# A change to a kernel

A Trainium2 kernel in Tile for eight cores. Each change is traced through the code before it is run; then its result is given, and at the end why.

## The inputs

From the reference program:

~~~python
D_MODEL = 1024
BATCH = 1
SEQ = 256
DEPTH = 2
N_HEADS = 16
HEAD_DIM = D_MODEL // N_HEADS
Q_BLOCK = 128
MOBA_BLOCK = 256
MOBA_TOPK = 3
N_BUCKETS = 32
MAX_DISTANCE = 128
D_FF = 2816
N_EXPERTS = 8
TOP_K = 2
D_FF_EXPERT = 3584
N_DENSE = (DEPTH + 1) // 2
N_MOE = DEPTH // 2
RMS_EPS = 1e-6
NEG_BIG = -1e30
kernel_name = 'hybrid_stickbreak_moba_moe_block'
_drawn_inputs = setup_float32
def setup_float32(seed: int = 0) -> dict:
    key = jax.random.key(0)
    ks = jax.random.split(key, 14)
    nrm = lambda k, shape, fan_in: jax.random.normal(k, shape, jnp.float32) * fan_in ** -0.5
    x = jax.random.normal(ks[0], (BATCH, SEQ, D_MODEL), jnp.float32)
    w_qkv = nrm(ks[1], (DEPTH, D_MODEL, 3 * D_MODEL), D_MODEL)
    w_o = nrm(ks[2], (DEPTH, D_MODEL, D_MODEL), D_MODEL)
    mixer_norm = 1.0 + 0.02 * jax.random.normal(ks[3], (DEPTH, D_MODEL), jnp.float32)
    ffn_norm = 1.0 + 0.02 * jax.random.normal(ks[4], (DEPTH, D_MODEL), jnp.float32)
    rel_bias = 0.5 * jax.random.normal(ks[5], (N_BUCKETS, N_HEADS), jnp.float32)
    w1 = nrm(ks[6], (N_DENSE, D_MODEL, D_FF), D_MODEL)
    w3 = nrm(ks[7], (N_DENSE, D_MODEL, D_FF), D_MODEL)
    w2 = nrm(ks[8], (N_DENSE, D_FF, D_MODEL), D_FF)
    router = nrm(ks[9], (N_MOE, D_MODEL, N_EXPERTS), D_MODEL)
    e_w1 = nrm(ks[10], (N_MOE, N_EXPERTS, D_MODEL, D_FF_EXPERT), D_MODEL)
    e_w3 = nrm(ks[11], (N_MOE, N_EXPERTS, D_MODEL, D_FF_EXPERT), D_MODEL)
    e_w2 = nrm(ks[12], (N_MOE, N_EXPERTS, D_FF_EXPERT, D_MODEL), D_FF_EXPERT)
    final_norm = 1.0 + 0.02 * jax.random.normal(ks[13], (D_MODEL,), jnp.float32)
    return {'x': x, 'w_qkv': w_qkv, 'w_o': w_o, 'mixer_norm': mixer_norm,
            'ffn_norm': ffn_norm, 'rel_bias': rel_bias, 'w1': w1, 'w3': w3, 'w2': w2,
            'router': router, 'e_w1': e_w1, 'e_w3': e_w3, 'e_w2': e_w2,
            'final_norm': final_norm}
def setup_float32(seed=0):
    import zlib
    import numpy as np
    out = dict(_drawn_inputs(seed))
    spreads = {}
    factors = {}
    for name, (base, spread) in spreads.items():
        noise = np.random.default_rng([zlib.crc32(name.encode()), seed]).standard_normal(out[name].shape)
        drawn = base * np.exp(spread * noise) if base else spread * noise
        out[name] = __import__('jax').numpy.asarray(drawn.astype(out[name].dtype))
    for name, factor in factors.items():
        out[name] = (out[name] * factor).astype(out[name].dtype)
    return out
def setup_inputs():
    return {k: jnp.asarray(v).astype(jnp.bfloat16) for k, v in setup_float32(0).items()}
~~~

## The kernel

This version passes the check below. Lines that stand in the diff are not repeated here, as marked.

~~~python
# ... lines 1 to 3 stand in the diff
from concourse import mybir
BF = mybir.dt.bfloat16
F32 = mybir.dt.float32
ACT = mybir.ActivationFunctionType
ALU = mybir.AluOpType
AX = mybir.AxisListType
CORES = ("core_a", "core_b", "hbm")
GROUPS = [list(range(8))]
# ... lines 12 to 18 stand in the diff
        "rel_bias": (None, CORES),
        "w1": (None, None, CORES),
        "w3": (None, None, CORES),
        "w2": (None, CORES, None),
        "router": (None, CORES, None),
        "e_w1": (None, CORES, None, None),
        "e_w3": (None, CORES, None, None),
        "e_w2": (None, CORES, None, None),
    }
def bucket_np(dist):
    n = np.maximum(dist, 0)
    nf = np.maximum(n, 1).astype(np.float32)
# ... lines 31 to 77 stand in the diff
    lrow_d = nc.dram_tensor("lrow", [2, 384], BF)
    pid = nc.sync.partition_id()
    ppid = nc.gpsimd.partition_id()
# ... lines 81 to 87 stand in the diff
    early = tc.alloc_tile_pool(name="early", bufs=1)
    def psum(shape=(128, 512), dt=F32):
        return ps.tile(list(shape), dt, name="pst", tag="pst")
    def mm(o, lhsT, rhs, start, stop, **kw):
        return PE.matmul(o, lhsT=lhsT, rhs=rhs, start=start, stop=stop, skip_group_check=True, **kw)
    prefetch = []
    def load(out, in_):
        i = SP.dma_start(out=out, in_=in_)
        if len(prefetch) >= OUTSTANDING:
            tc.add_manual_dep(i.ins, prefetch[-OUTSTANDING].ins.name, mybir.DependencyInfo(mybir.DependencyClass.Sync, mybir.DependencyReason.DATA), reason="prefetch depth")
        prefetch.append(i)
        return i
    with tc.manual_schedule():
        wz = main.tile([128, 512], BF, name="wz")
        DV.memset(wz[:], 0.0)
# ... lines 103 to 114 stand in the diff
            t = early.tile([128, 8, 3, 128], BF, name=f"wqkv{l}")[:] if l == 0 else l1w[:, :, 0:384].rearrange("p r (c f) -> p r c f", c=3)
            src = ins["w_qkv"][l].rearrange("(r p) (c f) -> p r c f", p=128, c=3)
            wq.append((t, src))
        def load_qkv(l, ld, hf=1):
            for c3 in range(3):
# ... lines 120 to 149 stand in the diff
                ld(out=wo[l][:, hf * 4:hf * 4 + 4, :], in_=ins["w_o"][l, hf * 512:(hf + 1) * 512].rearrange("(r p) n -> p r n", p=128))
        load_wo(0, load)
        w1 = early.tile([128, 8, 352], BF, name="w1")
        w3 = early.tile([128, 8, 352], BF, name="w3")
        w2 = early.tile([128, 3, 1024], BF, name="w2")
        for t, nm in ((w1, "w1"), (w3, "w3")):
            for r in range(0, 8, 2):
                load(out=t[:, r:r + 2, :], in_=ins[nm][0, r * 128:(r + 2) * 128].rearrange("(r p) f -> p r f", p=128))
# ... lines 158 to 166 stand in the diff
        PIECES = ((0, 640), (640, 768), (1408, 640), (2048, 768), (2816, 768))
        def load_up(i, q):
            a, w = PIECES[q]
            t = big.tile([128, 8, w], BF, name=f"ew{i}_{q}", tag=f"ew{i}_{q}")
            for r in range(8):
                load(out=t[:, r, 0:w], in_=ins[f"e_w{i}"][0, 0, r * 128:(r + 1) * 128, a:a + w])
            for f in range(a // 128, (a + w) // 128):
                ew[i, f] = t[:, :, f * 128 - a:f * 128 - a + 128]
        def load_down(h, f0, n, pool, tag):
            t = pool.tile([128, n, 512], BF, name=f"ew2_{h}_{f0}", tag=tag)
            for f in range(f0, f0 + n, 2):
                load(out=t[:, f - f0:f - f0 + 2, :],
                     in_=ins["e_w2"][0, 0, f * 128:(f + 2) * 128, h * 512:(h + 1) * 512].rearrange("(r p) f -> p r f", p=128))
            for f in range(f0, f0 + n):
                ew[2, h, f] = t[:, f - f0, :]
        for q in range(5):
            load_up(1, q)
            if q < 4:
                load_up(3, q)
        tiny = main.tile([128, 1], BF, name="tiny")
        def table(f):
            AC.activation(tiny[:], wz[:, 0:1], f)
        def warm(n):
            t = psum()
            for _ in range(n):
                mm(t[:], wz[:, 0:128], wz[:], True, True)
        def rsqrt_eps(dst, src):
# ... lines 194 to 209 stand in the diff
        def qkv(l, hT, rs, dg):
            w = wq[l][0]
            qT = work.tile([128, 256], BF, name="qT", tag="qT", bufs=1)
            kT = work.tile([128, 256], BF, name="kT", tag="kT", bufs=1)
            v = work.tile([128, 2, 128], BF, name="v", tag="v", bufs=1)
            ts = []
            for c3 in range(2):
                t = psum()
                for r in range(8):
                    mm(t[:, 0:256], w[:, r, c3, :], hT(r), r == 0, r == 7)
                ts.append(t)
            rb = rstd_bcast(dg)
            for c3, dst, sc in ((0, qT, 0.125), (1, kT, 1.0)):
                DV.scalar_tensor_tensor(out=dst[:], in0=ts[c3][:, 0:256], scalar=sc, in1=rb[:], op0=ALU.mult, op1=ALU.mult)
            def values():
                for j in range(2):
                    t = psum()
                    for r in range(8):
# ... lines 228 to 248 stand in the diff
            send = main.tile([128, 256], BF, name=f"s{name}")
            DV.scalar_tensor_tensor(out=send[:], in0=acc(), scalar=g, in1=hrg[:], op0=ALU.mult, op1=ALU.add)
# ... lines 251 to 264 stand in the diff
            return ms[:]
        table(ACT.Softplus)
        warm(10)
        ms0 = main.tile([128, 2], F32, name="ms0")
        gm0f = main.tile([128, 8], F32, name="gm0f")
# ... lines 270 to 285 stand in the diff
            z = psum()
            mm(z[:, 0:128], ident, cst("mask_t"), True, False)
            mm(z[:, 256:384], ident, cst("mask_t"), False, False)
            zs.append(z)
        values()
        for h in range(2):
            z = zs[h]
            hp = slice(h * 64, h * 64 + 64)
# ... lines 294 to 308 stand in the diff
            sps.append(sp)
# ... lines 310 to 316 stand in the diff
            wt = work.tile([128, 384], BF, name="wt", tag="p75", bufs=4)
            AC.activation(wt[:], zs[h][:, 0:384], ACT.Exp)
            hp = slice(h * 64, h * 64 + 64)
            mm(ot[hp, 0:256], v[:, 0, hp], wt[:, 0:256], True, False)
# ... lines 321 to 328 stand in the diff
            t = psum([128, 512], BF)
            PE.transpose(t[:, 0:128], x_ch[:, j, :], ident)
            DV.tensor_copy(h_r[:, j * 128:(j + 1) * 128], t[:, 0:128])
        gchf = main.tile([128, 3], F32, name="gchf")
        DV.tensor_copy(gchf[:], gch[:])
        warm(6)
        def wo_T(l, oall):
            t = psum()
            for r in range(8):
# ... lines 338 to 350 stand in the diff
        warm(7)
        rs, dg = rstd_diag(ms_of(msx1))
        hid = early.tile([128, 3, 256], BF, name="hid")
        for m in range(3):
            mw = 128 if m < 2 else 96
            ab = []
            for w in (w1, w3):
                t = psum()
                for r in range(8):
                    mm(t[0:mw, 0:256], w[:, r, m * 128:m * 128 + mw], hg1[:, r, :], r == 0, r == 7)
                ab.append(t)
            if m == 0:
                rb = rstd_bcast(dg)
            a = work.tile([128, 256], F32, name="a", tag="f1")
# ... lines 365 to 395 stand in the diff
        for h in range(2):
            z = psum()
            mm(z[:, 0:128], cst("flip"), tb[:, h, 128:256], True, False)
            mm(z[:, 128:384], cst("flip"), tb[:, h, :], False, False)
            zs.append(z)
        warm(7)
        rs, dg = rstd_diag(ms_of(msx2))
        qT, kT, v, values = qkv(1, lambda r: hg2[:, r, :], rs, dg)
        values()
        for h in range(2):
            z = zs[h]
            hp = slice(h * 64, h * 64 + 64)
            mm(z[:, 0:128], qT[hp, 0:128], kT[hp, 0:128], False, False)
            mm(z[:, 128:384], qT[hp, 128:256], kT[hp, :], False, True)
        mxs, pss, sms, dgs, pts = [], [], [], [], []
        for h in range(2):
            z = zs[h]
            mx = work.tile([128, 2], F32, name="mx", tag="mx")
            DV.tensor_reduce(mx[:, 0:1], z[:, 0:128], axis=AX.X, op=ALU.max, negate=True)
            DV.tensor_reduce(mx[:, 1:2], z[:, 128:384], axis=AX.X, op=ALU.max, negate=True)
            p = work.tile([128, 384], BF, name="p", tag="p75", bufs=4)
            sm = work.tile([128, 2], F32, name="sm", tag="sm")
            AC.activation(p[:, 0:128], z[:, 0:128], ACT.Exp, bias=mx[:, 0:1], accum_out=sm[:, 0:1])
# ... lines 419 to 440 stand in the diff
            mm(ot[hp, 0:256], v[:, 0, hp], pt[:, 0:256], True, False)
# ... lines 442 to 452 stand in the diff
        small = main.tile([128, 2, 9], F32, name="small")
        send3 = main.tile([128, 2, 128], BF, name="send3")
        t = psum()
        for j in range(2):
            mm(t[:, j * 8:j * 8 + 8], h_r3[:, j * 128:(j + 1) * 128], rtg[:], True, True)
        DV.tensor_copy(small[:, :, 0:8], t[:, 0:16].rearrange("p (j e) -> p j e", j=2))
        partial_ms(h_r3, small[:, :, 8])
        ht = psum()
        for j in range(2):
# ... lines 462 to 490 stand in the diff
        rs3 = main.tile([128, 2], F32, name="rs3")
        rsqrt_eps(rs3, red[:, :, 8])
        top = main.tile([128, 2, 8], F32, name="top")
        for j in range(2):
            DV.max(top[:, j, :], red[:, j, 0:8])
        le8 = main.tile([128, 2, 8], F32, name="le8")
        le = main.tile([128, 2], F32, name="le")
        for j in range(2):
            DV.tensor_tensor(out=le8[:, j, :], in0=red[:, j, 0:8], in1=eoh[:], op=ALU.mult)
        DV.tensor_reduce(le[:], le8[:], axis=AX.X, op=ALU.add)
        sel = main.tile([128, 2], F32, name="sel")
        DV.tensor_tensor(out=sel[:], in0=le[:], in1=top[:, :, 1], op=ALU.is_ge)
        selb = main.tile([128, 2], BF, name="selb")
# ... lines 504 to 517 stand in the diff
            for j in range(2):
                mm(t[:, 0:C], hg3[:, r, j, :], P[:, j, :], j == 0, j == 1)
            if r % 2 == 0:
                DV.tensor_copy(xe[:, r, :], t[:, 0:C])
            else:
                AC.copy(xe[:, r, :], t[:, 0:C])
        def gates():
            dl = main.tile([128, 2], F32, name="dl")
            DV.tensor_tensor(out=dl[:], in0=top[:, :, 0], in1=top[:, :, 1], op=ALU.add)
            DV.scalar_tensor_tensor(out=dl[:], in0=le[:], scalar=2.0, in1=dl[:], op0=ALU.mult, op1=ALU.subtract)
            DV.tensor_tensor(out=dl[:], in0=dl[:], in1=rs3[:], op=ALU.mult)
            gate = main.tile([128, 2], F32, name="gate")
            AC.activation(gate[:], dl[:], ACT.Tanh, scale=0.5)
            DV.tensor_scalar(gate[:], gate[:], 0.5, 0.5, op0=ALU.mult, op1=ALU.add)
# ... lines 532 to 540 stand in the diff
            for i in (1, 3):
                t = psum()
                for r in range(8):
                    mm(t[:, 0:C], ew[i, f][:, r, :], xe[:, r, :], r == 0, r == 7)
                ab.append(t)
            s = work.tile([128, C], BF, name="es", tag="es")
            AC.activation(s[:], ab[0][:, 0:C], ACT.Silu)
            DV.tensor_tensor(out=hidall[:, f, :], in0=ab[1][:, 0:C], in1=s[:], op=ALU.mult)
        for f in range(28):
            up(f)
        S = main.tile([C, 2, 128], BF, name="S")
        t = psum([128, 1024], BF)
        for j in range(2):
            PE.transpose(t[0:C, j * 128:(j + 1) * 128], PG[:, j, :], ident)
        for j in range(2):
            DV.tensor_copy(rows(S)[:, j], by_rank(t[0:C, 0:256])[:, j])
# ... lines 557 to 562 stand in the diff
        ft = psum()
# ... lines 564 to 569 stand in the diff
                for c in range(c0, c0 + n):
                    mm(y[:, c, 0:C], ew[2, c // 4, f][:, c % 4 * 128:c % 4 * 128 + 128], hidall[:, f, :], f == 0 and c == c0, f == 27)
        def piece(k):
            c0, n = PCS[k]
            w, hn = n * 128, n // 2
            ybT = work.tile([128, 4, C], BF, name="ybT", tag="ybT")
            DV.tensor_copy(ybT[:, 0:hn, :], y[:, c0:c0 + hn, 0:C])
            AC.copy(ybT[:, hn:n, :], y[:, c0 + hn:c0 + n, 0:C])
            yield
            t = psum([128, 1024], BF)
            for c in range(n):
                PE.transpose(t[0:C, c * 128:(c + 1) * 128], ybT[:, c, :], ident)
            yb = work.tile([C, 512], BF, name="yb", tag="yb")
            DV.tensor_copy(yb[:, 0:w // 2], t[0:C, 0:w // 2])
            AC.copy(yb[:, w // 2:w], t[0:C, w // 2:w])
            yield
            zs = zsend[:, 2 * c0 * 128:2 * (c0 + n) * 128]
            za = zall[:, 2 * c0 * 128:2 * (c0 + n) * 128]
            for j in range(2):
                t = psum()
                mm(t[:, 0:w], ident, zres[:, j, c0 * 128:c0 * 128 + w], True, False)
                mm(t[:, 0:w], S[:, j, :], yb[:, 0:w], False, True)
                if j == 0:
# ... lines 593 to 599 stand in the diff
            k = (0, 0, 1, 2)[g]
            c0, n = PCS[k]
            za = zall[:, 2 * c0 * 128:2 * (c0 + n) * 128].rearrange("p (j c) -> p j c", j=2)
            c = g * 256 - c0 * 128
            for j in range(2):
                mm(ft[g * 32:g * 32 + 32, 0:256], cb[:, a0 + 16 - 16 * j:a0 + 48 - 16 * j], za[:, j, c:c + 256], j == 0, j == 1, tile_position=(0, g * 32))
        down(0, 0, 28)
        p0 = piece(0)
        next(p0)
        down(1, 0, 10)
        next(p0)
        down(1, 10, 20)
        next(p0)
        down(1, 20, 28)
        p1 = piece(1)
        next(p1)
        down(2, 0, 10)
        next(p1)
        down(2, 10, 20)
        next(p1)
        down(2, 20, 28)
        p2 = piece(2)
        for _ in range(3):
            next(p2)
        warm(8)
        for g in range(4):
            total(g)
        fms = main.tile([128, 1], F32, name="fms")
# ... lines 628 to 639 stand in the diff
    late.release()
    big.release()
    rot.release()
    work.release()
    ps2.release()
    ps.release()
    main.release()
~~~

## The check

Each version is built for the chip and then run in the instruction-level simulator with its race detector on. The run must end, and the outputs must be finite and agree with the reference within bounds. A version can fail by a data race, a semaphore race, a deadlock, NaN or inf, wrong values, a read of memory that it has not written, or a refusal by the build. The simulator fills memory that was never written with NaN and refuses most reads of bytes that still belong to an earlier tile. Tile gives a tile its slot at its first write; tiles of one tag take their slots in the order in which the code first writes them, while other ready work may be reordered; a deadlock over slots is found when the kernel is built.

## Change 1, to the kernel above

~~~diff
--- before.py
+++ after.py
@@ -1,3 +1,4 @@
+import contextlib
 import numpy as np
 import ml_dtypes
 import concourse.bass as bass
@@ -12,7 +13,7 @@
 NEG = -1e30
 EPS = 1e-6
 C = 96
-OUTSTANDING = 4
+OUTSTANDING = 5
 def input_shard_spec():
     return {
         "w_o": (None, None, CORES),
@@ -31,47 +32,36 @@
     large = 16 + (np.log(nf / np.float32(16)) / np.float32(np.log(128 / 16)) * np.float32(16)).astype(np.int32)
     large = np.minimum(large, 31)
     return np.where(n < 16, n, large)
-def const_bf16():
+def consts():
     i = np.arange(128)
     ident = np.eye(128)
     mask_t = np.where(i[:, None] >= i[None, :], NEG, 0.0)
     ntri = np.where(i[:, None] >= i[None, :], -1.0, 0.0)
-    nones = -np.ones((128, 128))
     prefix = np.where(i[:, None] < i[None, :], 1.0, 0.0)
-    ones = np.ones((128, 128))
+    iota = np.broadcast_to(i[None, :], (128, 128))
+    pair = (i[:, None] % 32 == i[None, :] % 32).astype(float)
     rsum = np.where(i[:, None] % 16 == i[None, :] - 16, 1.0, 0.0)[:, 0:48]
+    parts = dict(ident=ident, mask_t=mask_t, ntri=ntri, flip=ident[::-1], prefix=prefix, iota=iota, pair=pair, rsum=rsum)
+    off, cols, at = {}, [], 0
+    for k, v in parts.items():
+        off[k] = (at, v.shape[1])
+        at += v.shape[1]
+        cols.append(v)
     d = np.arange(384) - 128
-    oh = np.zeros((128, 384))
+    oh = np.zeros((33, 384))
     b = bucket_np(d)
     for m in range(384):
         if d[m] < 0:
             oh[32, m] = NEG
         else:
             oh[b[m], m] = 1.0
-    parts = dict(ident=ident, flip=ident[::-1], mask_t=mask_t, ntri=ntri, nones=nones, prefix=prefix, ones=ones, rsum=rsum, oh=oh[:, ::-1])
-    off, cols, at = {}, [], 0
-    for k, v in parts.items():
-        off[k] = (at, v.shape[1])
-        at += v.shape[1]
-        cols.append(v)
-    return np.concatenate(cols, 1).astype(ml_dtypes.bfloat16), off
-def const_f32():
-    i = np.arange(128)
-    ident = np.eye(128)
-    ones = np.ones((128, 128))
-    iota = np.broadcast_to(i[None, :], (128, 128))
-    pair = (i[:, None] % 32 == i[None, :] % 32).astype(float)
-    return np.concatenate([ident, ones, iota, pair], 1).astype(np.float32)
+    return np.concatenate(cols, 1).astype(ml_dtypes.bfloat16), off, oh[:, ::-1].astype(ml_dtypes.bfloat16)
 def kernel(tc, ins, outs):
     nc = tc.nc
     out = outs[0]
-    cb_np, off = const_bf16()
-    cf_np = const_f32()
+    cb_np, off, oh_np = consts()
     cb_d = nc.inline_tensor(cb_np, name="cb")
-    cf_d = nc.inline_tensor(cf_np, name="cf")
-    esel_np = np.zeros((128, 15 * 128))
-    esel_np[:, 7 * 128:8 * 128] = np.eye(128)
-    esel_d = nc.inline_tensor(esel_np.astype(ml_dtypes.bfloat16), name="esel")
+    oh_d = nc.inline_tensor(oh_np, name="oh")
     eoh_np = np.zeros((128, 15))
     eoh_np[:, 7] = 1.0
     eoh_d = nc.inline_tensor(eoh_np.astype(np.float32), name="eoh")
@@ -81,7 +71,7 @@
     SP, PL, DV, AC, PE = nc.sync, nc.gpsimd, nc.vector, nc.scalar, nc.tensor
     main = tc.alloc_tile_pool(name="main", bufs=1)
     work = tc.alloc_tile_pool(name="work", bufs=2)
-    rot = tc.alloc_tile_pool(name="rot", bufs=3)
+    rot = tc.alloc_tile_pool(name="rot", bufs=4)
     big = tc.alloc_tile_pool(name="big", bufs=1)
     ps = tc.alloc_tile_pool(name="ps", bufs=6, space=bass.MemoryType.PSUM)
     ps2 = tc.alloc_tile_pool(name="ps2", bufs=1, space=bass.MemoryType.PSUM)
@@ -103,12 +93,10 @@
         cb = main.tile([128, cb_np.shape[1]], BF, name="cb_sb")
         x_sb = early.tile([128, 2, 1024], BF, name="x_sb")
         SP.dma_start(out=x_sb[:, 0, :], in_=ins["x"][0, 0:128, :])
-        AC.dma_start(out=cb[:, 0:256], in_=cb_d[:, 0:256])
+        AC.dma_start(out=cb[:, 0:128], in_=cb_d[:, 0:128])
         SP.dma_start(out=x_sb[:, 1, :], in_=ins["x"][0, 128:256, :])
         gm8 = main.tile([8, 128], BF, name="gm8")
         AC.dma_start(out=gm8[:], in_=ins["mixer_norm"][0].rearrange("(r p) -> r p", p=128))
-        cf = main.tile([128, cf_np.shape[1]], F32, name="cf_sb")
-        AC.dma_start(out=cf[:, 0:256], in_=cf_d[:, 0:256])
         l1w = big.tile([128, 8, 512], BF, name="l1w", tag="ew3_4")
         wq = []
         for l in range(2):
@@ -120,30 +108,25 @@
                 for a in range(0, 8, 8 // hf):
                     ld(out=wq[l][0][:, a:a + 8 // hf, c3, :], in_=wq[l][1][:, a:a + 8 // hf, c3, bass.ds(pid * 128, 128)])
         load_qkv(0, SP.dma_start)
-        SP.dma_start(out=cb[:, 256:], in_=cb_d[:, 256:])
+        AC.dma_start(out=cb[:, 128:], in_=cb_d[:, 128:])
         def cst(name, w=None):
             a, n = off[name]
             return cb[:, a:a + (w or n)]
-        ident, ident_f, ones_f, iota_f, pair_f = cst("ident"), cf[:, 0:128], cf[:, 128:256], cf[:, 256:384], cf[:, 384:512]
+        ident = cst("ident")
+        ones = main.tile([128, 128], BF, name="ones")
+        DV.memset(ones[:], 1.0)
+        nones = main.tile([128, 128], BF, name="nones")
+        DV.memset(nones[:], -1.0)
+        ones_f = main.tile([128, 128], F32, name="ones_f")
+        DV.memset(ones_f[:], 1.0)
+        ident_f = main.tile([128, 128], F32, name="ident_f")
+        oh = early.tile([33, 384], BF, name="oh_sb")
         relb = main.tile([33, 2], BF, name="relb")
         DV.memset(relb[:], 1.0)
         mhalf = main.tile([128, 2], F32, name="mhalf")
         DV.memset(mhalf[:], -0.5)
-        x_ch = main.tile([128, 2, 128], BF, name="x_ch")
-        PL.dma_start(out=x_ch[:], in_=ins["x"][0, :, bass.ds(ppid * 128, 128)].rearrange("(j p) d -> p j d", p=128))
-        gch = main.tile([128, 3], BF, name="gch")
-        for i, (nm, l) in enumerate((("ffn_norm", 0), ("mixer_norm", 1), ("ffn_norm", 1))):
-            PL.dma_start(out=gch[:, i:i + 1], in_=ins[nm][l, bass.ds(ppid * 128, 128)].rearrange("(p o) -> p o", o=1))
         PL.dma_start(out=relb[0:32, :], in_=ins["rel_bias"][:, :])
-        grow = early.tile([1, 128], BF, name="grow")
-        PL.dma_start(out=grow[:, 0:128], in_=ins["ffn_norm"][1:2, bass.ds(ppid * 128, 128)])
-        rt = main.tile([128, 8], BF, name="rt")
-        PL.dma_start(out=rt[:], in_=ins["router"][0])
-        eoh = main.tile([128, 8], F32, name="eoh_sb")
-        PL.dma_start(out=eoh[:], in_=eoh_d[:, bass.ds(7 - ppid, 8)])
-        gfin = main.tile([128, 256], BF, name="gfin")
-        fn = ins["final_norm"][0:256]
-        PL.dma_start(out=gfin[:], in_=bass.AP(tensor=fn.tensor, offset=fn.offset, ap=[[256, 4], [0, 32], [1, 256]]))
+        PL.dma_start(out=oh[:], in_=oh_d[:, :])
         wo = [early.tile([128, 8, 128], BF, name="wo0")[:], l1w[:, :, 384:512]]
         def load_wo(l, ld):
             for hf in range(2):
@@ -158,9 +141,6 @@
         for r in range(3):
             w = 128 if r < 2 else 96
             load(out=w2[0:w, r, :], in_=ins["w2"][0, r * 128:r * 128 + w])
-        load(out=cf[:, 256:], in_=cf_d[:, 256:])
-        esel = main.tile([128, 1024], BF, name="esel_sb")
-        load(out=esel[:], in_=esel_d[:, bass.ds(896 - pid * 128, 1024)])
         load_qkv(1, load, 2)
         load_wo(1, load)
         ew = {}
@@ -194,16 +174,17 @@
             w = dst.shape[1]
             DV.tensor_scalar(dst[:], src, EPS, None, op0=ALU.add)
             PL.tensor_tensor(out=dst[:], in0=dst[:], in1=mhalf[:, 0:w], op=ALU.pow)
-        def rstd_diag(ms):
+        def rstd_diag(ms, between=lambda: None):
             rs = work.tile([128, 2], F32, name="rs", tag="rs")
             rsqrt_eps(rs, ms)
+            between()
             dg = work.tile([128, 256], F32, name="dg", tag="f1")
-            for j in range(2):
-                DV.tensor_scalar(dg[:, j * 128:(j + 1) * 128], ident_f, rs[:, j:j + 1], None, op0=ALU.mult)
+            DV.tensor_scalar(dg[:, 0:128], ident_f[:], rs[:, 0:1], None, op0=ALU.mult)
+            AC.activation(dg[:, 128:256], ident_f[:], ACT.Copy, scale=rs[:, 1:2])
             return rs, dg
         def rstd_bcast(dg):
             rp = psum()
-            mm(rp[:, 0:256], ones_f, dg[:], True, True)
+            mm(rp[:, 0:256], ones_f[:], dg[:], True, True)
             rb = work.tile([128, 256], F32, name="rb", tag="rb")
             DV.tensor_copy(rb[:], rp[:, 0:256])
             return rb
@@ -228,21 +209,25 @@
                         mm(t[:, 0:128], hT(r)[:, j * 128:(j + 1) * 128], w[:, r, 2, :], r == 0, r == 7)
                     AC.activation(v[:, j, :], t[:, 0:128], ACT.Copy, scale=rs[:, j:j + 1])
             return qT, kT, v, values
-        def exchange(mine, every, **kw):
-            with tc.collective(replica_groups=GROUPS, shared_outs=[every], sems=1) as cc:
-                (recv,) = cc.sems
-                inc = cc.remote_dma_broadcast_einops(every, mine, remote_sem=recv, **kw)
-                cc.wait_inc(recv, inc, acquire=[every])
-        def allgather(mine, every):
-            exchange(mine[:], every[:], repeat="R p f -> S p R f")
+        def open_block(outs, n):
+            st = contextlib.ExitStack()
+            cc = st.enter_context(tc.collective(replica_groups=GROUPS, shared_outs=outs, sems=n))
+            return st, cc, list(cc.sems)
+        def exchange(blk, mine, every, **kw):
+            _, cc, sems = blk
+            sem = sems.pop(0)
+            inc = cc.remote_dma_broadcast_einops(every, mine, remote_sem=sem, **kw)
+            return lambda: cc.wait_inc(sem, inc, acquire=[every])
+        def allgather(blk, mine, every):
+            return exchange(blk, mine, every, repeat="R p f -> S p R f")
         def partial_ms(hr, dst):
             sq = work.tile([128, 256], BF, name="sq", tag="sq", bufs=1)
             AC.activation(sq[:], hr[:], ACT.Square, scale=1.0 / 32)
             t = psum()
             for j in range(2):
-                mm(t[:, j:j + 1], sq[:, j * 128:(j + 1) * 128], cst("ones", 1), True, True)
+                mm(t[:, j:j + 1], sq[:, j * 128:(j + 1) * 128], ones[:, 0:1], True, True)
             AC.copy(dst, t[:, 0:2])
-        def norm_exchange(name, acc, hr, g, hnew):
+        def norm_exchange(blk, name, acc, hr, g, hnew, hg, msx):
             hrg = work.tile([128, 256], F32, name="hrg", tag="hrg", bufs=1)
             AC.activation(hrg[:], hr[:], ACT.Copy, scale=g)
             yield
@@ -251,14 +236,11 @@
             DV.tensor_tensor(out=hnew[:], in0=acc(), in1=hr[:], op=ALU.add)
             sms = main.tile([128, 2], F32, name=f"m{name}")
             partial_ms(hnew, sms[:])
-            hg = rot.tile([128, 8, 256], BF, name=f"hg{name}", tag="g4")
-            msx = main.tile([128, 8, 2], F32, name=f"ms{name}")
-            with tc.collective(replica_groups=GROUPS, shared_outs=[hg[:], msx[:]], sems=2) as cc:
-                a = cc.remote_dma_broadcast_einops(hg[:], send[:], remote_sem=cc.sems[0], repeat="R p f -> S p R f")
-                b = cc.remote_dma_broadcast_einops(msx[:], sms[:], remote_sem=cc.sems[1], repeat="R p f -> S p R f")
-                cc.wait_inc(cc.sems[0], a, acquire=[hg[:]])
-                cc.wait_inc(cc.sems[1], b, acquire=[msx[:]])
-            yield hg, msx
+            w1_ = allgather(blk, send[:], hg[:])
+            w2_ = allgather(blk, sms[:], msx[:])
+            w1_()
+            w2_()
+            yield
         def ms_of(msx):
             ms = work.tile([128, 2], F32, name="ms", tag="ms")
             DV.tensor_reduce(ms[:], msx[:].rearrange("p r j -> p j r"), axis=AX.X, op=ALU.add)
@@ -270,16 +252,41 @@
         gt = psum([128, 1024], BF)
         PE.transpose(gt[:, 0:8], gm8[:], ident[0:8, 0:8])
         DV.tensor_copy(gm0f[:], gt[:, 0:8])
+        DV.tensor_copy(ident_f[:], ident)
         xgT = early.tile([128, 8, 256], BF, name="xgT")
         for j in range(2):
-            junk = rot.tile([128, 1024], BF, name="junk", tag="g4")
+            junk = early.tile([128, 1024], BF, name=f"junk{j}")
             AC.activation(junk[:], x_sb[:, j, :], ACT.Square, scale=1.0 / 32, accum_out=ms0[:, j:j + 1])
-        for r in range(8):
+        def x_transposed(r):
             t = psum([128, 1024], BF)
             for j in range(2):
                 PE.transpose(t[:, j * 128:(j + 1) * 128], x_sb[:, j, r * 128:(r + 1) * 128], ident)
-            DV.tensor_scalar(xgT[:, r, :], t[:, 0:256], gm0f[:, r:r + 1], None, op0=ALU.mult)
-        rs, dg = rstd_diag(ms0[:])
+            if r % 2 == 0:
+                DV.tensor_scalar(xgT[:, r, :], t[:, 0:256], gm0f[:, r:r + 1], None, op0=ALU.mult)
+            else:
+                AC.activation(xgT[:, r, :], t[:, 0:256], ACT.Copy, scale=gm0f[:, r:r + 1])
+        rs, dg = rstd_diag(ms0[:], lambda: [x_transposed(r) for r in range(8)])
+        x_ch = main.tile([128, 2, 128], BF, name="x_ch")
+        PL.dma_start(out=x_ch[:], in_=ins["x"][0, :, bass.ds(ppid * 128, 128)].rearrange("(j p) d -> p j d", p=128))
+        gch = main.tile([128, 3], BF, name="gch")
+        for i, (nm, l) in enumerate((("ffn_norm", 0), ("mixer_norm", 1), ("ffn_norm", 1))):
+            PL.dma_start(out=gch[:, i:i + 1], in_=ins[nm][l, bass.ds(ppid * 128, 128)].rearrange("(p o) -> p o", o=1))
+        grow = early.tile([1, 128], BF, name="grow")
+        PL.dma_start(out=grow[:, 0:128], in_=ins["ffn_norm"][1:2, bass.ds(ppid * 128, 128)])
+        rt = main.tile([128, 8], BF, name="rt")
+        PL.dma_start(out=rt[:], in_=ins["router"][0])
+        eoh = main.tile([128, 8], F32, name="eoh_sb")
+        PL.dma_start(out=eoh[:], in_=eoh_d[:, bass.ds(7 - ppid, 8)])
+        gfin = main.tile([128, 256], BF, name="gfin")
+        fn = ins["final_norm"][0:256]
+        PL.dma_start(out=gfin[:], in_=bass.AP(tensor=fn.tensor, offset=fn.offset, ap=[[256, 4], [0, 32], [1, 256]]))
+        hg1 = rot.tile([128, 8, 256], BF, name="hg1", tag="g4")
+        pall = rot.tile([128, 8, 256], BF, name="pall", tag="g4")
+        hg2 = rot.tile([128, 8, 256], BF, name="hg2", tag="g4")
+        oall0 = rot.tile([128, 8, 256], BF, name="oall0", tag="g4")
+        msx1 = main.tile([128, 8, 2], F32, name="msx1")
+        msx2 = main.tile([128, 8, 2], F32, name="msx2")
+        blk = open_block([oall0[:], hg1[:], msx1[:], pall[:], hg2[:], msx2[:]], 6)
         qT, kT, v, values = qkv(0, lambda r: xgT[:, r, :], rs, dg)
         zs, sps = [], []
         for h in range(2):
@@ -294,15 +301,10 @@
             mm(z[:, 0:256], kT[hp, 0:128], qT[hp, :], False, False)
             mm(z[:, 256:384], kT[hp, 128:256], qT[hp, 128:256], False, False)
         bt = psum()
-        mm(bt[0:2, 0:384], relb[:, :], cst("oh")[0:33, :], True, True)
+        mm(bt[0:2, 0:384], relb[:, :], oh[:], True, True)
         brow = main.tile([2, 384], BF, name="brow")
         DV.tensor_copy(brow[:], bt[0:2, 0:384])
         PL.dma_start(out=lrow_d[:, :], in_=brow[:])
-        tb = main.tile([128, 2, 256], BF, name="tb")
-        for h in range(2):
-            base = lrow_d[h, 0:256]
-            src = bass.AP(tensor=base.tensor, offset=base.offset, ap=[[1, 128], [1, 256]])
-            PL.dma_start(out=tb[:, h, :], in_=src)
         for h in range(2):
             sp = work.tile([128, 384], BF, name="sp", tag="p75", bufs=4)
             AC.activation(sp[:], zs[h][:, 0:384], ACT.Softplus)
@@ -310,7 +312,7 @@
         for h in range(2):
             z, sp = zs[h], sps[h]
             mm(z[:, 0:256], cst("ntri"), sp[:, 0:256], False, False)
-            mm(z[:, 128:256], cst("nones"), sp[:, 256:384], False, False)
+            mm(z[:, 128:256], nones[:], sp[:, 256:384], False, False)
             mm(z[:, 256:384], cst("ntri"), sp[:, 256:384], False, True)
         ot = psum()
         for h in range(2):
@@ -321,8 +323,14 @@
             mm(ot[hp, 128:256], v[:, 1, hp], wt[:, 256:384], False, True)
         oT = main.tile([128, 256], BF, name="oT0")
         DV.tensor_copy(oT[:], ot[:, 0:256])
-        oall = rot.tile([128, 8, 256], BF, name="oall0", tag="g4")
-        allgather(oT, oall)
+        allgather(blk, oT[:], oall0[:])()
+        tb = main.tile([128, 2, 256], BF, name="tb")
+        for h in range(2):
+            base = lrow_d[h, 0:256]
+            src = bass.AP(tensor=base.tensor, offset=base.offset, ap=[[1, 128], [1, 256]])
+            PL.dma_start(out=tb[:, h, :], in_=src)
+        zres = main.tile([128, 2, 1024], BF, name="zres")
+        PL.memset(zres[:], 0.0)
         table(ACT.Silu)
         h_r = main.tile([128, 256], F32, name="h_r0")
         for j in range(2):
@@ -338,13 +346,13 @@
                 mm(t[:, 0:256], wo[l][:, r, :], oall[:, r, :], r == 0, r == 7)
             return t[:, 0:256]
         h_r1 = main.tile([128, 256], F32, name="h_r1")
-        nx = norm_exchange("1", lambda: acc, h_r, gchf[:, 0:1], h_r1)
+        nx = norm_exchange(blk, "1", lambda: acc, h_r, gchf[:, 0:1], h_r1, hg1, msx1)
         next(nx)
-        acc = wo_T(0, oall)
-        hg1, msx1 = next(nx)
+        acc = wo_T(0, oall0)
+        next(nx)
         gb = main.tile([128, 128], BF, name="gb")
         t = psum()
-        mm(t[:, 0:128], cst("ones")[0:1, :], grow[:, :], True, True)
+        mm(t[:, 0:128], ones[0:1, :], grow[:, :], True, True)
         DV.tensor_copy(gb[:], t[:, 0:128])
         rtg = main.tile([128, 8], F32, name="rtg")
         DV.tensor_scalar(rtg[:], rt[:], gchf[:, 2:3], None, op0=ALU.mult)
@@ -365,31 +373,37 @@
             DV.tensor_tensor(out=a[0:mw], in0=ab[0][0:mw, 0:256], in1=rb[0:mw], op=ALU.mult)
             s = work.tile([128, 256], BF, name="s", tag="s")
             AC.activation(s[0:mw], a[0:mw], ACT.Silu)
-            b = work.tile([128, 256], F32, name="b", tag="f1")
+            b = work.tile([128, 256], BF, name="b", tag="b")
             DV.tensor_tensor(out=b[0:mw], in0=ab[1][0:mw, 0:256], in1=rb[0:mw], op=ALU.mult)
             DV.tensor_tensor(out=hid[0:mw, m, :], in0=s[0:mw], in1=b[0:mw], op=ALU.mult)
-        part = rot.tile([128, 8, 256], BF, name="part", tag="g4")
-        for n in range(8):
-            t = psum()
-            for m in range(3):
-                mw = 128 if m < 2 else 96
-                mm(t[:, 0:256], w2[0:mw, m, n * 128:(n + 1) * 128], hid[0:mw, m, :], m == 0, m == 2)
+        part = early.tile([128, 8, 256], BF, name="part")
+        ts = [psum() for _ in range(4)]
+        for ms in ((0, 1), (2,)):
+            for n in range(8):
+                for m in ms:
+                    mw = 128 if m < 2 else 96
+                    mm(ts[n // 2][:, n % 2 * 256:n % 2 * 256 + 256], w2[0:mw, m, n * 128:(n + 1) * 128], hid[0:mw, m, :], m == 0 and n % 2 == 0, m == 2)
+        for n in range(4):
             if n % 2 == 0:
-                DV.tensor_copy(part[:, n, :], t[:, 0:256])
+                DV.tensor_copy(part[:, 2 * n:2 * n + 2, :], ts[n][:].rearrange("p (a b) -> p a b", a=2))
             else:
-                AC.copy(part[:, n, :], t[:, 0:256])
-        pall = rot.tile([128, 8, 256], BF, name="pall", tag="g4")
-        exchange(part[:], pall[:], rearrange="R p S f -> S p R f")
+                AC.copy(part[:, 2 * n:2 * n + 2, :], ts[n][:].rearrange("p (a b) -> p a b", a=2))
+        exchange(blk, part[:], pall[:], rearrange="R p S f -> S p R f")()
         table(ACT.Exp)
         h_r2 = main.tile([128, 256], F32, name="h_r2")
-        nx = norm_exchange("2", lambda: acc, h_r1, gchf[:, 1:2], h_r2)
+        nx = norm_exchange(blk, "2", lambda: acc, h_r1, gchf[:, 1:2], h_r2, hg2, msx2)
         next(nx)
         warm(8)
         t = psum()
         for r in range(8):
             mm(t[:, 0:256], ident, pall[:, r, :], r == 0, r == 7)
         acc = t[:, 0:256]
-        hg2, msx2 = next(nx)
+        next(nx)
+        blk[0].close()
+        oall1 = rot.tile([128, 8, 256], BF, name="oall1", tag="g4")
+        hg3 = rot.tile([128, 8, 2, 128], BF, name="hg3", tag="g4")
+        lgx = main.tile([128, 8, 2, 9], F32, name="lgx")
+        blk = open_block([oall1[:], lgx[:], hg3[:]], 3)
         early.release()
         late = tc.alloc_tile_pool(name="late", bufs=1)
         zs = []
@@ -419,22 +433,25 @@
             AC.activation(p[:, 128:384], z[:, 128:384], ACT.Exp, bias=mx[:, 1:2], accum_out=sm[:, 1:2])
             pss.append(p)
             sms.append(sm)
-        table(ACT.Silu)
         warm(4)
         ot = psum()
-        for h in range(2):
-            p, sm = pss[h], sms[h]
+        drs = []
+        for h in range(2):
             ri = work.tile([128, 2], F32, name="ri", tag="ri")
-            DV.reciprocal(ri[:], sm[:])
+            DV.reciprocal(ri[:], sms[h][:])
             dr = work.tile([128, 2, 128], BF, name="dr", tag="dr")
             for j in range(2):
                 DV.tensor_scalar(dr[:, j, :], ident, ri[:, j:j + 1], None, op0=ALU.mult)
             t = psum()
             for i in range(3):
-                mm(t[:, i * 128:(i + 1) * 128], p[:, i * 128:(i + 1) * 128], dr[:, min(i, 1), :], i == 0, i == 2)
+                mm(t[:, i * 128:(i + 1) * 128], pss[h][:, i * 128:(i + 1) * 128], dr[:, min(i, 1), :], i == 0, i == 2)
             pt = work.tile([128, 384], BF, name="pt", tag="p75", bufs=4)
-            DV.tensor_copy(pt[:], t[:, 0:384])
+            if h == 0:
+                AC.copy(pt[:], t[:, 0:384])
+            else:
+                DV.tensor_copy(pt[:], t[:, 0:384])
             pts.append(pt)
+        table(ACT.Silu)
         for h in range(2):
             pt = pts[h]
             hp = slice(h * 64, h * 64 + 64)
@@ -442,11 +459,10 @@
             mm(ot[hp, 128:256], v[:, 1, hp], pt[:, 256:384], False, True)
         oT = main.tile([128, 256], BF, name="oT1")
         DV.tensor_copy(oT[:], ot[:, 0:256])
-        oall = rot.tile([128, 8, 256], BF, name="oall1", tag="g4")
-        allgather(oT, oall)
+        allgather(blk, oT[:], oall1[:])()
         warm(8)
         h_r3 = main.tile([128, 256], F32, name="h_r3")
-        acc = wo_T(1, oall)
+        acc = wo_T(1, oall1)
         DV.tensor_tensor(out=h_r3[:], in0=acc, in1=h_r2[:], op=ALU.add)
         load_up(3, 4)
         load_down(0, 0, 28, late, "ew2_a")
@@ -462,29 +478,23 @@
             PE.transpose(ht[:, j * 128:(j + 1) * 128], h_r3[:, j * 128:(j + 1) * 128], ident_f)
         for j in range(2):
             DV.tensor_tensor(out=send3[:, j, :], in0=ht[:, j * 128:(j + 1) * 128], in1=gb[:, 0:128], op=ALU.mult)
-        hg3 = rot.tile([128, 8, 2, 128], BF, name="hg3", tag="g4")
-        lgx = main.tile([128, 8, 2, 9], F32, name="lgx")
-        with tc.collective(replica_groups=GROUPS, shared_outs=[hg3[:], lgx[:]], sems=2) as cc:
-            b = cc.remote_dma_broadcast_einops(lgx[:], small[:], remote_sem=cc.sems[1], repeat="R p j e -> S p R j e")
-            a = cc.remote_dma_broadcast_einops(hg3[:], send3[:], remote_sem=cc.sems[0], repeat="R p j e -> S p R j e")
-            cc.wait_inc(cc.sems[1], b, acquire=[lgx[:]])
-            cc.wait_inc(cc.sems[0], a, acquire=[hg3[:]])
-        zres = main.tile([128, 2, 1024], BF, name="zres")
+        wb = exchange(blk, small[:], lgx[:], repeat="R p j e -> S p R j e")
+        wa = exchange(blk, send3[:], hg3[:], repeat="R p j e -> S p R j e")
+        wb()
+        wa()
+        blk[0].close()
         def by_rank(ap):
             return ap.rearrange("k (s j p) -> k j s p", j=2, p=16)
         def rows(t):
             return t[:].rearrange("k j (s p) -> k j s p", p=16)
         h_rb = main.tile([128, 2, 128], BF, name="h_rb")
-        for j in range(2):
-            DV.tensor_copy(rows(h_rb)[:, j], by_rank(h_r3[:])[:, j])
-        for j in range(2):
-            for n in range(2):
-                t = psum()
-                mm(t[:], h_rb[:, j, :], esel[:, n * 512:(n + 1) * 512], True, True)
-                if n == 0:
-                    DV.tensor_copy(zres[:, j, 0:512], t[:])
-                else:
-                    AC.copy(zres[:, j, 512:1024], t[:])
+        AC.copy(rows(h_rb)[:, 0], by_rank(h_r3[:])[:, 0])
+        AC.copy(rows(h_rb)[:, 1], by_rank(h_r3[:])[:, 1])
+        t = psum([128, 1024], BF)
+        for j in range(2):
+            PE.transpose(t[:, j * 128:(j + 1) * 128], h_rb[:, j, :], ident)
+        h_tb = main.tile([128, 2, 128], BF, name="h_tb")
+        AC.copy(h_tb[:], t[:, 0:256].rearrange("p (j d) -> p j d", j=2))
         warm(3)
         red = main.tile([128, 2, 9], F32, name="red")
         DV.tensor_reduce(red[:], lgx[:].rearrange("p r j e -> p j e r"), axis=AX.X, op=ALU.add)
@@ -504,14 +514,14 @@
         DV.tensor_copy(selb[:], sel[:])
         pp = psum()
         mm(pp[:, 0:2], cst("prefix"), selb[:], True, False)
-        mm(pp[:, 1:2], cst("ones"), selb[:, 0:1], False, True)
+        mm(pp[:, 1:2], ones[:], selb[:, 0:1], False, True)
         selr = main.tile([128, 2], F32, name="selr")
         DV.tensor_tensor(out=selr[:], in0=sel[:], in1=rs3[:], op=ALU.mult)
         pos = main.tile([128, 2], F32, name="pos")
         DV.tensor_copy(pos[:], pp[:, 0:2])
         P = main.tile([128, 2, C], BF, name="P")
         for j in range(2):
-            DV.tensor_scalar(P[:, j, :], iota_f[:, 0:C], pos[:, j:j + 1], selr[:, j:j + 1], op0=ALU.is_equal, op1=ALU.mult)
+            DV.tensor_scalar(P[:, j, :], cst("iota", C), pos[:, j:j + 1], selr[:, j:j + 1], op0=ALU.is_equal, op1=ALU.mult)
         xe = main.tile([128, 8, C], BF, name="xe")
         for r in range(8):
             t = psum()
@@ -532,9 +542,10 @@
             DV.tensor_tensor(out=gate[:], in0=gate[:], in1=sel[:], op=ALU.mult)
             PG = main.tile([128, 2, C], BF, name="PG")
             for j in range(2):
-                DV.tensor_scalar(PG[:, j, :], iota_f[:, 0:C], pos[:, j:j + 1], gate[:, j:j + 1], op0=ALU.is_equal, op1=ALU.mult)
+                DV.tensor_scalar(PG[:, j, :], cst("iota", C), pos[:, j:j + 1], gate[:, j:j + 1], op0=ALU.is_equal, op1=ALU.mult)
             return PG
         PG = gates()
+        PL.dma_start(out=zres[:, :, bass.ds(ppid * 128, 128)], in_=h_tb[:])
         hidall = late.tile([128, 28, C], BF, name="hidall")
         def up(f):
             ab = []
@@ -557,6 +568,8 @@
         load_down(1, 0, 10, big, "ew1_0")
         load_down(1, 10, 10, big, "ew3_0")
         load_down(1, 20, 8, big, "ew1_1")
+        pair_f = main.tile([128, 128], F32, name="pair_f")
+        DV.tensor_copy(pair_f[:], cst("pair"))
         fin = big.tile([128, 5120], BF, name="fin", tag="ew3_2")
         fall = big.tile([128, 8, 256], BF, name="fall", tag="ew3_3")
         y = ps2.tile([128, 8, 128], F32, name="y")
@@ -564,6 +577,7 @@
         PCS = ((0, 4), (4, 2), (6, 2))
         zall = fin[:, 0:2048]
         zsend = fin[:, 2048:4096]
+        blk = open_block([zall, fall[:]], 4)
         def down(k, f0, f1):
             c0, n = PCS[k]
             for f in range(f0, f1):
@@ -593,7 +607,7 @@
                     DV.tensor_copy(zs[:, 0:w], t[:, 0:w])
                 else:
                     AC.copy(zs[:, w:2 * w], t[:, 0:w])
-            exchange(zs, za, rearrange="R (S p) f -> S (R p) f")
+            exchange(blk, zs, za, rearrange="R (S p) f -> S (R p) f")()
             yield
         a0 = off["rsum"][0]
         def total(g):
@@ -628,12 +642,13 @@
         junk3 = fin[:, 4096:4352]
         AC.activation(junk3, ft[:, 0:256], ACT.Square, scale=1.0 / 32, accum_out=fms[:])
         fm = psum()
-        mm(fm[:, 0:1], pair_f, fms[:], True, True)
+        mm(fm[:, 0:1], pair_f[:], fms[:], True, True)
         frs = main.tile([128, 1], F32, name="frs")
         rsqrt_eps(frs, fm[:, 0:1])
         fo = main.tile([128, 256], BF, name="fo")
         DV.scalar_tensor_tensor(out=fo[:], in0=ft[:, 0:256], scalar=frs[:], in1=gfin[:], op0=ALU.mult, op1=ALU.mult)
-        allgather(fo, fall)
+        allgather(blk, fo[:], fall[:])()
+        blk[0].close()
         for g in range(4):
             (SP, AC)[g % 2].dma_start(out=out[0, :, g * 256:(g + 1) * 256].rearrange("(r p) f -> p r f", p=32),
                                       in_=fall[g * 32:g * 32 + 32, :, :])
~~~

### Trace

**Step 1. The hunks in order.**
- Constants: `OUTSTANDING` goes from 4 to 5. `cf`, `esel` and bf16 `ones`/`nones` leave the tables. `cb` is now ident, mask_t, ntri, flip, prefix, iota, pair, rsum (944 columns), and `oh` is its own 33-row tensor.
- Pools: `rot` goes from 3 to 4 buffers.
- Loads: `cb[:, 0:128]` then `cb[:, 128:]` on the AC queue. `ones`, `nones`, `ones_f` are memset, and `ident_f` is now a tile. The small PL loads move later.
- `rstd_diag`: gains `between`, and half of `dg` moves to ScalarE.
- Collectives: three long blocks with 6, 3 and 4 semaphores.
- Stem: `junk0`, `junk1` and later `part` go to `early`; `x_transposed` alternates engines.
- Tag `g4` now holds hg1, pall, hg2, oall0, then oall1, hg3.
- Dense FFN down-projection: four PSUM tiles with two outputs per bank. `b` gets its own work tag.
- Layer-1 attention: `pt` copies are split over two engines, and the table load moves.
- MoE: `zres` is a memset plus a dynamic DMA of `h_tb`, and `pair_f` is copied from `cb`.

**Step 2. Constants.** Does every name have a writer before its first read? `DV.tensor_copy(ident_f[:], ident)` stands before `rstd_diag(ms0[:], ...)`, and its source is the first AC load. `mask_t`, `ntri`, `flip`, `prefix`, `iota`, `pair` and `rsum` lie in `cb[:, 128:]`, loaded before use; Tile supplies the waits. iota runs to 127 and is exact in bf16. `oh` has 33 rows against `relb` with 33, and row 32 of relb keeps 1.0 from the memset. These close.

**Step 3. Operand form.** `ident_f` was `cf[:, 0:128]`, a view; now it is the tile itself. The diff adds `[:]` in `rstd_diag`, but the unchanged line `PE.transpose(ht[:, j * 128:(j + 1) * 128], h_r3[...], ident_f)` passes the bare tile. Whether the builder accepts a bare tile as an operand is not settled by the printed code, and the Trainium skill does not say. This remains an open risk of refusal.

**Step 4. PSUM grouping for `part`.** `ts` holds 4 of 6 `pst` slots. For n=0, m=0 has start True over columns 0:256, and m=1 adds. For n=1, m=0 has start False: its bits were cleared by n=0's start in the same bank, so it overwrites columns 256:512. n=7 writes the second half of ts[3] after n=6 cleared that bank. The second pass, m=2, adds with 96 contraction rows. The Trainium skill's PSUM page describes this idiom: one clearing matmul per bank, disjoint columns. Values are right.

**Step 5. Slots of `g4`.** First writes in code order are oall0, hg1, pall, hg2, filling four slots. oall1 needs one back: oall0's last read is `wo_T(0, oall0)`, long past. hg3 takes the next, hg1, read last in the dense FFN. Four 4096-byte slots, and no tile waits on a later one.

**Step 6. Semaphores.** Block 1 pops for oall0, hg1, msx1, pall, hg2, msx2: six of six. Block 2 pops for oall1, lgx, hg3: three of three. Block 3 pops for three pieces and `fall`: four of four. Each semaphore has one exchange and one wait. `part` lives in `early`, and `blk[0].close()` precedes `early.release()`. Three pieces use disjoint ranges of zsend and zall.

**Step 7. zres.** `PL.memset(zres[:], 0.0)` fills it, then `zres[:, :, bass.ds(ppid * 128, 128)]` receives `h_tb`, the transpose of `h_rb`. The old matmul by `esel` put that same transpose at column pid*128. These two overlapping writes to one tile are ordered by Tile, and GpSimd touches only SBUF here.

**Step 8. SBUF space.** Growth is not small, so bytes per partition are added.
- `big`: widths 640+768+640+768+768 = 3584, times 8 rows times 2 bytes = 57344 for each of ew1 and ew3. Later users of the tags fit: 10 × 512 × 2 = 10240 and `fin` 5120 × 2 = 10240. Sum 114688.
- `rot`: 4 × 4096 = 16384.
- `early`: x_sb 4096, wqkv0 6144, wo0 2048, w1 and w3 11264, w2 6144, xgT 4096, hid 1536, grow 256, oh 768, junk0 and junk1 4096, part 4096. Sum 44544.
- `late`: 28672 + 5376 = 34048, below early, so early sets the peak.
- `work`: f1 2048, rb 2048, qT/kT/v 1536, sq 512, hrg 1024, p75 3072, s 1024, b 1024, dr 1024, es 384, ybT 1536, yb 2048, five small tags 320. Sum 17600.
- `main`: wz 1024, cb 1888, gm8/ones/nones 768, ones_f/ident_f 1024, x_ch 512, gfin 512, msx 128, brow 768, oT 1024, tb 1024, zres 4096, h_r0 to h_r3 4096, gb 256, sends 1024, lgx 576, send3 512, h_rb/h_tb 1024, top/le8 128, small/red 144 and up, P/PG 768, xe 1536, S 512, pair_f 512, fo 512: about 24400. Some twenty-two tiny tiles add up to 700 with padding, giving about 25000.

Total: 114688 + 16384 + 44544 + 17600 + 25000 = about 218200. The Trainium skill's SBUF page gives 224 KiB active less 16 KiB of descriptor scratch, about 208 KiB or 212992 bytes. The excess is about 5200 bytes.

**Step 9. Does the same sum admit the earlier version?** Removing oh, junk and part gives early 35584; rot is 12288; work without tag b is 16576; main with the larger cb, cf 2048 and esel 2048, less ones, nones, ones_f, ident_f, pair_f and h_tb, is about 27300. Total about 206400, which is under 212992 by about 6.5 KB. The count agrees with a passing build before and an overflow after. `early` grew by 8960, `rot` by 4096 and `work` by 1024, while `main` shrank by only about 2300.

**Step 10. Does a shared lifetime recover the excess?** `early` is allocated while main, work, rot and big are all open; those four are released only at the end. `l1w` already shares tag `ew3_4` and was not counted twice. Under a plain sum per pool, nothing gives the bytes back. How the builder packs tiles inside an open pool is not shown, and the 208 KiB figure is approximate, which leaves some doubt.

**Step 11. Weighing.** PSUM grouping, slots, semaphores and values close. Two matters remain, both met at build time: the SBUF total about 5 KB over the usable space, and the bare `ident_f` operand. The first is the stronger. The forecast is a refusal by the build, with a pass possible if the space limit or packing is more generous than counted.

Verdict before the run: the build refuses it (chance of passing: 42 in 100).

### Result

The version was refused by the build.

~~~text
ValueError: Not enough space for pool "early" with 43.5 kb per partition, max_allocated=0 in MemoryType.SB. There was 38.125 kb per partition left
Pool allocated at kernel.py:90
~~~

## Trying a fix

Step 8 found this fault: its 44544 bytes for `early` are exactly the message's 43.5 kb, against 38.125 kb left. A repair must save 5.375 kb. Sharing one `junk` slot saves 2 kb, and `part` in the slot of the finished `xgT` saves 4 kb.

~~~diff
--- before.py
+++ after.py
@@ -254,7 +254,7 @@
         DV.tensor_copy(gm0f[:], gt[:, 0:8])
         DV.tensor_copy(ident_f[:], ident)
-        xgT = early.tile([128, 8, 256], BF, name="xgT")
-        for j in range(2):
-            junk = early.tile([128, 1024], BF, name=f"junk{j}")
+        xgT = early.tile([128, 8, 256], BF, name="xgT", tag="xgT")
+        for j in range(2):
+            junk = early.tile([128, 1024], BF, name=f"junk{j}", tag="junk")
             AC.activation(junk[:], x_sb[:, j, :], ACT.Square, scale=1.0 / 32, accum_out=ms0[:, j:j + 1])
         def x_transposed(r):
@@ -377,5 +377,5 @@
             DV.tensor_tensor(out=b[0:mw], in0=ab[1][0:mw, 0:256], in1=rb[0:mw], op=ALU.mult)
             DV.tensor_tensor(out=hid[0:mw, m, :], in0=s[0:mw], in1=b[0:mw], op=ALU.mult)
-        part = early.tile([128, 8, 256], BF, name="part")
+        part = early.tile([128, 8, 256], BF, name="part", tag="xgT")
         ts = [psum() for _ in range(4)]
         for ms in ((0, 1), (2,)):
~~~

`early` falls to 37.5 kb, 0.625 kb under the space left; `late`, about 33.25 kb, fits too. `part` waits only for the layer-0 projections' reads of `xgT`, which precede it by two collectives' data, and the junk output is never read, so no slot cycle arises. The main risk is a fault hidden behind the allocation error, in the long collective blocks or the dynamic write to `zres`. Chance of passing: 72 in 100.

The patched version passed the check.

The run confirms that the patched version builds and passes the check; it was not run on a chip. The patch cures the fault for the check by removing bytes. It gives up separate slots for the two `junk` tiles and adds a wait of `part` on the reads of `xgT`. Neither saving was tested alone, though 5.375 kb needs both. The slot of `x_sb`, equally large, could have held `part`.

## Why change 1 failed

The deciding rule is that tiles of one tag share that tag's slots, while without `offset=` each further tag adds its own, and that a pool must fit in what the open pools leave. It comes from the code's use of pools and the build's refusal; the Trainium skill's SBUF page supplies the roughly 208 KiB. Before the change, `junk` and `part` used the `g4` slots in `rot` and cost `early` nothing. They now add 8 kb to `early` and `oh` adds 0.75 kb, while the fourth `rot` buffer and the new tag `b` take a further 5 kb from the space left for it.

On a chip. The build refuses this version, so no program exists and nothing reaches a chip.

The trace in hindsight. The forecast of a refusal was right, and steps 8 and 9 decided it. The trace's excess of about 5200 bytes falls some 300 short of the 5504 that the message implies. The trace rounded `main`, and the 208 KiB is itself approximate.

The doubt in step 3 about the bare `ident_f` in `PE.transpose` is settled: the patched version keeps that operand and builds. The doubt in step 10, whether packing or a looser limit might recover the bytes, is settled by the refusal. The patched version also bears out, in the build and the simulator, the conclusions of steps 4, 5, 6 and 7.

To carry over. When a change moves scratch tiles out of a rotating tag into a pool of one buffer, or adds buffers to a pool, add up every pool that is open at once in bytes per partition and compare with the roughly 208 KiB usable. Where no shared tag is given, count a name formatted with the loop index as a separate tile for each trip.
